# A change to a kernel

A Trainium2 kernel in raw Bass. Each change is traced through the code before it is run; then its result is given, and at the end why.

## The inputs

From the reference program:

~~~python
D_MODEL = 1024
BATCH = 1
SEQ = 512
DEPTH = 2
MIX_WIDTH = D_MODEL
MLA_WIDTH = D_MODEL // 2
SGU_WIDTH = D_MODEL // 4
POOL_WIDTH = D_MODEL // 4
MLA_HEADS = 4
V_HEAD = MLA_WIDTH // MLA_HEADS
QK_NOPE = 64
QK_ROPE = 32
QK_HEAD = QK_NOPE + QK_ROPE
Q_LORA = D_MODEL // 4
KV_LORA = D_MODEL // 8
ROPE_THETA = 10000.0
Q_BLOCK = 128
SGU_HEADS = 4
SGU_HEAD_DIM = SGU_WIDTH // SGU_HEADS
CHUNK = 128
POOL_WINDOWS = (2, 4, 8, 16)
POOL_GROUPS = len(POOL_WINDOWS)
POOL_GROUP_DIM = POOL_WIDTH // POOL_GROUPS
IN_WIDTH = Q_LORA + KV_LORA + QK_ROPE + 2 * SGU_WIDTH + POOL_WIDTH
FFN_HIDDEN = -(-8 * D_MODEL // (3 * 256)) * 256
EPS = 1e-6
N_MIXERS = 3
PLE_DIM = 256
D_FF = 4 * D_MODEL
RMS_EPS = 1e-6
SC_WIDTH = 3
ATTN_HEAD_DIM = 128
ATTN_HEADS_PER_GROUP = D_MODEL // ATTN_HEAD_DIM
DILATED_PATTERNS = ((128, 1), (512, 4), (2048, 16))
N_ATTN_GROUPS = len(DILATED_PATTERNS)
ROPE_THETA_2 = 500000.0
ROPE_DIM = ATTN_HEAD_DIM // 4
D_RNN = 1280
N_LRU_BLOCKS = 10
def setup_inputs(seed=0):
    out = dict(first_inputs(seed))
    for name, value in second_inputs(seed + 1).items():
        if name != "x":
            out[name + "_2"] = value
    return out
def setup_inputs(seed=0):
    import zlib
    import numpy as np
    out = dict(_drawn_inputs(seed))
    spreads = {}
    factors = {'g_mix_norm': 3.517,
     'g_q_lat': 8.0,
     'g_kv_lat': 4.245,
     'g_q_head': 7.304,
     'g_k_head': 7.752,
     'g_sgu_v': 46.781,
     'b_spatial': 34.461,
     'g_out_mla': 19.668,
     'g_out_sgu': 25.855,
     'g_out_pool': 30.512,
     'g_ffn_norm': 6.238,
     'norm_ple_2': 64.0,
     'norm_mix_2': 8.0,
     'norm_mlp_2': 8.0,
     'attn_w_qkv_2': 8.0,
     'attn_w_o_2': 8.0,
     'ple_w_gate_2': 3.58}
    for name, (base, spread) in spreads.items():
        noise = np.random.default_rng([zlib.crc32(name.encode()), seed]).standard_normal(out[name].shape)
        drawn = base * np.exp(spread * noise) if base else spread * noise
        out[name] = __import__('jax').numpy.asarray(drawn.astype(out[name].dtype))
    for name, factor in factors.items():
        out[name] = (out[name] * factor).astype(out[name].dtype)
    return out
~~~

## The kernel

This version passes the check below. Parts that the changes do not touch are left out, as marked.

~~~python
import math
from contextlib import ExitStack, contextmanager
import numpy as np
import concourse.bass as bass
from concourse import mybir
F32 = mybir.dt.float32
F32R = mybir.dt.float32r
BF16 = mybir.dt.bfloat16
I32 = mybir.dt.int32
ACT = mybir.ActivationFunctionType
ALU = mybir.AluOpType
P = 128
T = 512
D = 1024
DT = D // P
Q_LORA, KV_LORA, ROPE = 256, 128, 32
NOPE, QK_HEAD, V_HEAD, HEADS = 64, 96, 128, 4
# ... lines 18 to 21 left out
BATCH_HEADS = 4
# ... lines 23 to 25 left out
EPS = 1e-6
MASKED = -1e30
TOK = T // P
LOW_PIECES = 4
# ... lines 30 to 43 stand in the diff
    "ple":   dict(slabs=5, tiles=11, drains=(2, 2, 2, 2, 2, 2, 2, 3), hidden=0, squares=8, sums=1),
    "attn":  dict(slabs=40, tiles=46, drains=(13, 13, 13, 13, 7, 7, 8, 8), hidden=0, squares=8, sums=1),
    "final": dict(slabs=0, tiles=0, drains=(0, 0, 0, 0, 0, 0, 0, 1), hidden=0, squares=8, sums=1),
}
ORDER = [("mix", 0, "mix_norm"), ("ffn", 0, "ffn_norm"), ("mix", 1, "mix_norm"), ("ffn", 1, "ffn_norm"),
# ... lines 49 to 51 left out
class Phase:
    def __init__(self, kind, layer, gain, before):
        self.kind, self.layer = kind, layer
        self.gain = COLUMN_AT[gain] + layer * DT
        self.slab = before.slab + KINDS[before.kind]["slabs"] if before else 0
        self.tile = before.tile + KINDS[before.kind]["tiles"] if before else 0
        self.hidden = before.hidden + KINDS[before.kind]["hidden"] if before else 0
        self.norm = before.norm + 1 if before else 0
        self.squares = before.squares + KINDS[before.kind]["squares"] if before else 0
        self.sums = before.sums + KINDS[before.kind]["sums"] if before else 0
        self.from_psum = before is not None and before.kind != "ple"
        self.added_up = before.added_up + (DT if before.from_psum else 0) if before else 0
        self.drain = [a + b for a, b in zip(before.drain, KINDS[before.kind]["drains"])] if before else [0] * 8
# ... lines 65 to 75 left out
PAIR_AT = (0, 512, 1024, 1408, PROBS)
EXCHANGE = 384
CEILING = 80.0
def tile_columns(n):
    at = 256 * n if n <= 4 else 1152 + 256 * (n - 5)
# ... lines 81 to 113 left out
def build(nc, a):
    ctx = ExitStack()
    with ctx:
        def sb(name, shape, dt=F32, stack=ctx):
            return stack.enter_context(nc.sbuf_tensor(name, shape, dt))
# ... lines 119 to 129 left out
        wl = sb("w_low", [P, 2, SLAB], F32R)
        rstd = sb("rstd", [P, T])
        rope = sb("rope", [P, 2, T])
        ident = sb("ident", [P, P])
# ... lines 134 to 141 stand in the diff
        with ExitStack() as s:
            hh2 = sb("mlp_high", [P, MLP_HALF, T], F32R, s)
            hl2 = sb("mlp_low", [P, MLP_HALF, T], F32R, s)
            ph = sb("ple_high", [P, 2, T], F32R, s)
            pl = sb("ple_low", [P, 2, T], F32R, s)
            pj = sb("ple_proj", [P, DT, T], F32, s)
        with ExitStack() as s:
            qk1 = sb("qk1", [P, 2 * HEADS, T], F32, s)
            vt1 = sb("v_tok1", [P, TOK, HEADS * V_HEAD], F32, s)
            lath = sb("lat_high", [P, 3, T], F32R, s)
            latl = sb("lat_low", [P, 3, T], F32R, s)
# ... lines 153 to 169 left out
            nar = sb("token_cols", [P, 232], F32, s)
# ... lines 171 to 195 left out
        with ExitStack() as s:
            W = sb("work", [P, 8, T], F32, s)
        with ExitStack() as s:
# ... lines 199 to 201 left out
            own = sb("own_stats", [P, 2, 4, 2, 2], F32, s)
# ... lines 203 to 207 left out
        RSH = 7
# ... lines 209 to 213 left out
        ps = ctx.enter_context(nc.psum_tensor("psum", [P, 8, T], F32))
# ... lines 215 to 217 left out
        slab_done = sem("slab_done")
        tile_done = sem("tile_done")
        drained = [sem(f"drained{b}") for b in range(8)]
# ... lines 221 to 230 left out
        ones_set = sem("ones_set")
        halves_set = sem("halves_set")
# ... lines 233 to 251 left out
        dve_step = sem("dve_step")
# ... lines 253 to 255 left out
        narrow_squares = sem("narrow_squares")
        narrow_summed = sem("narrow_summed")
# ... lines 258 to 270 left out
        head_ready = sem("head_ready")
# ... lines 272 to 311 left out
        def gcol(c, rows=P):
            return cols[0:rows, c:c + 1]
        def tile_end(ph, j):
            slab, tile = ph
            return (tile_done, tile + j // 2 + 1) if j % 2 == 0 else (slab_done, slab + j // 2 + 1)
        def out_run(p):
            return p.slab + KINDS[p.kind]["slabs"] - 4, p.tile + KINDS[p.kind]["tiles"] - 4
# ... lines 319 to 321 left out
            s, t = p.slab + KINDS[p.kind]["slabs"], p.tile + KINDS[p.kind]["tiles"] - (DT - 1)
# ... lines 323 to 352 left out
        def _(sp):
# ... lines 354 to 356 left out
            sp.dma_start(cols[:], a["cols"]).then_inc(const_landed, 16)
# ... lines 358 to 380 left out
            for h in range(2):
                part = slice(h * HALF, (h + 1) * HALF)
                for m in range(DT):
                    sp.wait_ge(out_ready, DT * h + m + 1)
                    sp.dma_start(a["out"][m * P:(m + 1) * P, part], x[:, m, part]).then_inc(out_written, 16)
            sp.wait_ge(out_written, 16 * 2 * DT)
# ... lines 387 to 400 stand in the diff
                s = n % 2
                for q in range(LOW_PIECES):
                    part = slice(q * SLAB // LOW_PIECES, (q + 1) * SLAB // LOW_PIECES)
# ... lines 404 to 429 left out
            def split_run(a, b):
# ... lines 431 to 433 left out
                if a // 2 < b // 2:
                    with pool.Fori(a // 2, b // 2) as i:
                        for s in range(2):
                            pool.wait_ge(slab_done, i * 2 + (s - 1))
# ... lines 438 to 440 left out
            def split_third(p):
                n = p.slab + 8
                pool.wait_ge(slab_done, n - 1)
# ... lines 444 to 493 left out
            def pieces(n, highs, lows):
                s = n % 2
                for q in highs:
# ... lines 497 to 501 left out
                    ins = pool.tensor_scalar(wh[:, s, part], stage[:, s, part], 1.0, 1.0, ALU.mult, ALU.mult)
                    if q == LOW_PIECES - 1:
                        ins.then_inc(high_written, 1)
                for q in lows:
# ... lines 506 to 508 left out
                    ins = pool.tensor_tensor(wl[:, s, part], stage[:, s, part], wh[:, s, part].bitcast(F32), ALU.subtract)
                    if q == LOW_PIECES - 1:
                        ins.then_inc(slab_split, 1)
            def scale_head(H):
                pool.wait_ge(factors_made, H + 1)
                for n in range(2, TILES):
                    at, w = tile_columns(n)
# ... lines 516 to 536 left out
            at = 0
            for p in PHASES:
                if p.kind == "mix":
                    split_run(at, p.slab + 6)
                    at = p.slab + 6
# ... lines 542 to 552 left out
                    at = p.slab + 9
                if p.kind == "attn":
                    for batch in range(2):
                        split_run(at, p.slab + 18 * batch + 19)
                        attention(p, batch)
                        at = p.slab + 18 * batch + 20
            split_run(at, N_SLABS)
        @block.tensor
        def _(pe):
            def triple(out, wa, wb, ra, rb, start, stop):
                pe.matmul(out, wa, ra, start=start, stop=False)
                pe.matmul(out, wa, rb, start=False, stop=False)
                return pe.matmul(out, wb, ra, start=False, stop=stop)
            def blk(s, b):
                return wh[:, s, b * P:(b + 1) * P], wl[:, s, b * P:(b + 1) * P]
            def tiles(t):
                return [t[:, k, :] for k in range(DT)]
# ... lines 570 to 572 left out
            def take(p, b):
                at_least(pe, drained[b], p.drain[b] + used[b])
                used[b] += 1
            def start_phase(p):
                used[:] = [0] * 8
            sums = [0, 0]
# ... lines 579 to 666 left out
            def up(p, j0, slabs, opening):
# ... lines 668 to 714 left out
            def half_sum(h, squares):
                pe.wait_ge(squares_added, sums[0] + squares)
                for c in range(2):
                    at = h * HALF + c * P
# ... lines 719 to 736 left out
            def ple(p):
# ... lines 738 to 740 left out
                for m in range(8):
# ... lines 742 to 744 left out
                    last.then_inc(tile_done if m < 7 else slab_done, 1)
                for j in range(4):
                    pe.wait_ge(slab_split, p.slab + 2 + j)
                    if j == 0:
                        take(p, 0)
                        take(p, 1)
                        for k in range(8):
                            pe.wait_ge(x_low, 8 * p.norm + k + 1)
                            for m in range(2):
                                last = triple(ps[:, m, :], *blk((p.slab + 1) % 2, 2 * k + m), xh[:, k, :], xl[:, k, :],
                                              k == 0, k == 7)
                                if k == 7:
                                    last.then_inc(tile_done if m == 0 else slab_done, 1)
# ... lines 758 to 762 left out
                    for m in range(2):
# ... lines 764 to 767 left out
                        last.then_inc(tile_done if m == 0 else slab_done, 1)
# ... lines 769 to 774 left out
            narrow = [0]
# ... lines 776 to 782 left out
            def narrow_sum(rows, at):
                n = narrow[0]
                pe.wait_ge(narrow_squares, n + 1)
                for c in range(TOK):
                    last = pe.matmul(ps[:, 6, at + c:at + c + 1], W[rows, n % 2, c * P:(c + 1) * P], ones[rows, 0:1],
# ... lines 788 to 799 stand in the diff
                L = p.layer
                s0 = p.slab
                first_slab(p, (0, 1))
# ... lines 803 to 810 left out
                for c in range(TOK):
# ... lines 812 to 814 left out
                    for k in range(8):
# ... lines 816 to 821 left out
                        last = triple(out, ha, la, hb, lb, k == 0, k == 7)
                    last.then_inc(tile_done if c < 3 else slab_done, 1)
                    if c == 1:
                        narrow_sum(slice(64, 96), TOK * 3)
# ... lines 826 to 845 stand in the diff
                           wh[:, s, 12 * P:16 * P], wl[:, s, 12 * P:16 * P], True, True) \
                        .then_inc(tile_done if c < 3 else slab_done, 1)
                    if c in (0, 2):
                        paired_sum(c // 2)
                def input_steps(j, steps):
                    slab = s0 + 4 if j >= 2 else s0 + 5
                    for k in steps:
# ... lines 853 to 857 left out
                        if k == 7:
                            last.then_inc(tile_done if j % 2 == 0 else slab_done, 1)
                def spread(h):
                    b = 7 - h % 2
                    pe.wait_ge(factors_ready, L * HEADS + h + 1)
# ... lines 863 to 966 left out
            def scores(H, k):
# ... lines 968 to 971 left out
                for n in (2 * k, 2 * k + 1):
                    if n < 4:
                        for g in (1, 2):
                            at = (n % 2) * 256 + (g - 1) * P
                            last = pe.matmul(ps[:, k, at:at + P], qk2[:, 4 * g + h, n * P:(n + 1) * P],
                                             qk2[:, 12 + 4 * g + h, n * P:(n + 1) * P], start=True, stop=True)
                    else:
                        i = n - 4
                        at, w = tile_columns(n)
# ... lines 981 to 992 left out
            def turn_pair(H, k):
# ... lines 994 to 1001 left out
                for n in range((PAIR_AT[k + 1] - PAIR_AT[k]) // P):
                    at = PAIR_AT[k] + n * P
# ... lines 1004 to 1023 left out
            def attn(p):
# ... lines 1025 to 1046 left out
                for batch in range(2):
# ... lines 1048 to 1063 left out
                    for g in range(GROUPS):
                        for half in range(2):
# ... lines 1066 to 1073 left out
                            for c in range(TOK):
# ... lines 1075 to 1084 left out
                                for k in range(4):
                                    kk = 4 * half + k
# ... lines 1087 to 1092 left out
                                if half == 1 and c < 3:
                                    last.then_inc(tile_done, 1)
                            last.then_inc(slab_done, 1)
                    for j in range(BATCH_HEADS):
                        H = H0 + j
                        if j < BATCH_HEADS - 1:
# ... lines 1099 to 1106 left out
                            if j == 0:
                                for b in (4, 5):
                                    pe.wait_ge(drained[b], p.drain[b] + used[b])
# ... lines 1110 to 1112 left out
                            if j == 0:
                                for b in (6, 7):
                                    pe.wait_ge(drained[b], p.drain[b] + used[b])
# ... lines 1116 to 1148 left out
                        pe.wait_ge(o_copied, H + 1)
                        plain_slab(p, j0 + 21, (6, 7), rh, rl)
            def final(p):
                take(p, 3)
# ... lines 1153 to 1159 stand in the diff
            for p in PHASES:
                start_phase(p)
                programs[p.kind](p)
        @block.scalar
        def _(act):
# ... lines 1165 to 1186 left out
            def root(b, n, rows=P):
                state["sums"] += 1
                act.wait_ge(summed, state["sums"])
                at_least(act, rstd_ready, state["roots"])
                state["roots"] += 1
                act.activation(W[0:rows, ROOT, :], ps[0:rows, b, :], ACT.Sqrt, scale=1.0 / n,
                               bias=gcol(COLUMN_AT["eps"], rows)).then_inc(drained[b], 1)
# ... lines 1194 to 1197 left out
            def open_first(p):
                for m in range(DT):
                    act.wait_ge(*x_ready(p, None, m))
                    if m % 2:
                        at_least(act, x_low, m - 3)
                        act.activation(ps[:, 6 + m // 2 % 2, :], x[:, m, :], ACT.Copy, scale=gcol(p.gain + m)).then_inc(x_gained, 1)
                    act.activation(xh[:, m, :], x[:, m, :], ACT.Copy, scale=gcol(p.gain + m)).then_inc(x_scaled, 1)
# ... lines 1205 to 1210 left out
            def open_norm(p, before, first_square):
                for m in range(DT):
                    act.wait_ge(*x_ready(p, before, m))
                    act.activation(xh[:, m, :], x[:, m, :], ACT.Copy, scale=gcol(p.gain + m)).then_inc(x_scaled, 1)
# ... lines 1215 to 1288 left out
            def ple_gate(p):
                following = PHASES[PHASES.index(p) + 1]
                if p.layer == 0:
                    act.wait_ge(slab_done, p.slab)
# ... lines 1293 to 1303 left out
            def mix_loads(p):
                act.wait_ge(slab_done, p.slab)
                mix_constants(load, p.layer)
            nsq = [0]
            def narrow_square(src, rows):
                n = nsq[0]
                at_least(act, narrow_summed, n - 1)
                act.activation(W[rows, n % 2, :], src, ACT.Square).then_inc(narrow_squares, 1)
                nsq[0] += 1
            def narrow_root(p, k, dst, src, n):
                act.wait_ge(var_ready, 3 * p.layer + k)
                act.activation(dst, src, ACT.Sqrt, scale=1.0 / n, bias=col("eps")).then_inc(var_root, 1)
            def mix(p):
                L = p.layer
                if L:
                    mix_loads(p)
                every, rot = slice(0, P), slice(64, 96)
                for j in range(3):
                    act.wait_ge(*tile_end((p.slab, p.tile), j))
                    narrow_square(ps[:, j, :], every)
                    gain = COLUMN_AT["q_lat"] + 2 * L + j if j < 2 else COLUMN_AT["kv_lat"] + L
# ... lines 1325 to 1327 left out
                act.wait_ge(*tile_end((p.slab, p.tile), 3))
# ... lines 1329 to 1333 left out
                for c in range(TOK):
                    if c % 2 == 0:
                        act.wait_ge(*((tile_done, p.tile + 4) if c < 2 else (slab_done, p.slab + 3)))
                    ins = act.activation(W[:, 5, 0:256], ps[:, 4 + c // 2, (c % 2) * 256:(c % 2) * 256 + 256], ACT.Square,
                                         accum_out=nar[:, 64 + c:65 + c])
                    if c < TOK - 1:
                        step(ins)
                    else:
                        ins.then_inc(sgu_squares, 1)
# ... lines 1343 to 1357 stand in the diff
                        half = slice(NOPE * e, NOPE * (e + 1))
                        ins = act.activation(qk1[0:NOPE, 2 * (2 * j + e) + 1, :], ps[half, 2 + j, :], ACT.Copy,
                                             scale=cols[half, gain:gain + 1])
# ... lines 1361 to 1367 stand in the diff
                    act.wait_ge(gate_ready, L * 2 + 2)
                    square_tiles([u[:, 0, :], u[:, 1, :]])
                def pool_scaled():
                    for f in range(2):
                        act.wait_ge(z_done, L * 4 + 1 + f)
                        act.activation(po[:, f, :], ps[:, 2 + f, :], ACT.Copy, scale=col("pool_scale", 2 * L + f)) \
                            .then_inc(drained[2 + f], 1)
                    for f in range(2):
                        act.wait_ge(drained[2 + f], p.drain[2 + f] + 4)
# ... lines 1377 to 1381 left out
                for t in range(steps + 2):
# ... lines 1383 to 1389 left out
                    if t >= 2:
# ... lines 1391 to 1393 left out
                        if i == 0:
                            at_least(act, values_done, L * HEADS + h)
                        act.activation(pt1[:, 0:i + 1, i * P:(i + 1) * P],
                                       ps[:, 6 + r % 2, 0:(i + 1) * P].rearrange("p (k q) -> p k q", q=P), ACT.Copy) \
                            .then_inc(drained[6 + r % 2], 1)
                        if i == 1 and h >= 1:
                            o_copy(p, h - 1)
# ... lines 1401 to 1410 stand in the diff
                split_after(p, 7, mix_high[0:4], [o1[:, h, :] for h in range(HEADS)])
            def o_copy(p, h):
                act.wait_ge(values_done, p.layer * HEADS + h + 1)
                act.activation(o1[:, h, :], ps[:, h % 2, :], ACT.Copy).then_inc(drained[h % 2], 1)
            def split_after(p, n, dsts, srcs):
                for k, (dst, src) in enumerate(zip(dsts, srcs)):
                    act.wait_ge(scaled, DT * p.layer + n - 3 + k + 1)
                    split_tile(dst, src)
            def attn(p):
                act.wait_ge(phase_landed, state["landed"])
                act.activation(mask2[:], mask_landing[:, 0:4 * P], ACT.Copy).then_inc(mask_ready, 1)
                act.activation(turn[:], mask_landing[:, 4 * P:], ACT.Copy).then_inc(mask_ready, 1)
                act.wait_ge(mask_ready, 2)
                def exponential(H, n):
                    at, w = tile_columns(n)
# ... lines 1426 to 1429 left out
                    act.activation(tile, tile, ACT.Exp, scale=-1.0, bias=stat_of[:, 0:1], accum_out=stat_of[:, 1:2]).then_inc(tile_exp, 1)
# ... lines 1431 to 1433 left out
                def copy_turned(H, k):
# ... lines 1435 to 1437 left out
                    act.activation(pt2[:, k, 0:w], ps[:, 4 + k % 2, 0:w], ACT.Copy).then_inc(pair_copied[k], 1)
                for batch in range(2):
                    t0 = p.tile + 21 * batch + 12
                    s0 = p.slab + 18 * batch + 12
                    H0 = BATCH_HEADS * batch
                    for g in range(GROUPS):
# ... lines 1444 to 1446 left out
                        for c in range(TOK):
                            if (g, c) == (2, 3):
                                stats_exponential(H0)
                            act.wait_ge(*((tile_done, t0 + 3 * g + c + 1) if c < 3 else (slab_done, s0 + 2 * g + 2)))
                            if batch == 0:
                                act.wait_ge(drained[6], p.drain[6] + 1)
                            elif g == 0:
                                act.wait_ge(pair_valued, PAIRS * H0)
                            at = 4 + c if g else 8 + c
                            act.activation(v2(g, c), ps[:, 4 + c, :], ACT.Copy, scale=stat[:, at:at + 1]).then_inc(drained[4 + c], 1)
# ... lines 1457 to 1501 left out
        def _(dve):
# ... lines 1503 to 1603 left out
            def mlp(p):
# ... lines 1605 to 1607 left out
                for half in range(2):
                    h0, t0, s0 = p.hidden + 16 * half, p.tile + 15 * half, p.slab + 16 * half
# ... lines 1610 to 1657 left out
            def last_gates(p, following, run, fn0):
# ... lines 1659 to 1669 left out
                def add_square(n):
# ... lines 1671 to 1677 left out
                    else:
                        dve.wait_ge(squares_added, k)
                        tt(acc, acc, src, ALU.add).then_inc(squares_added, 1)
                    state["sq"] += 1
                    state["added"] += 1
                for n, (m, part, b) in enumerate(LAST_TILES):
                    if n < 6:
                        dve.wait_ge(*tile_end(run, m))
# ... lines 1686 to 1696 left out
                    tt(x[:, m, part], ps[:, b, part], x[:, m, part], ALU.add).then_inc(x_updated, 1)
# ... lines 1698 to 1707 left out
            def ple(p):
# ... lines 1709 to 1715 left out
                for m in range(DT + 1):
                    if m < DT:
                        dve.wait_ge(*tile_end(run, m))
                        tt(ps[:, m, :], ps[:, m, :], rstd[:], ALU.mult).then_inc(gate_scaled, 1)
                    if m >= 1:
# ... lines 1721 to 1723 left out
                        tt(ps[:, k, :], ps[:, k, :], x[:, k, :], ALU.add).then_inc(x_updated, 1)
# ... lines 1725 to 1727 left out
                        accumulate_sum(following, p, m - 3)
            def rotate(tile, r0, signal):
                rows = slice(r0, r0 + ROPE)
                step(dve.stream_shuffle(W[rows, RSH, :], tile[rows, :], [(i + 16) % 32 for i in range(32)]))
# ... lines 1732 to 1737 stand in the diff
                dve.tensor_copy(dst, ps[:, b, :].rearrange("p (c q) -> p c q", q=q)[:, :, 0]).then_inc(drained[b], 1)
                dve.wait_ge(drained[b], p.drain[b] + 1)
            def apply(tile, gain, rs, n_signal=scaled):
                rows = tile.shape[0]
                return dve.scalar_tensor_tensor(out=tile, in0=tile, scalar=cols[0:rows, gain:gain + 1], in1=rs,
                                                op0=ALU.mult, op1=ALU.mult)
            def mix(p):
                L = p.layer
                sb0 = split_base_mix(p)
                d = p.drain
# ... lines 1748 to 1752 left out
                def low_of_latent(j):
                    gain = COLUMN_AT["q_lat"] + 2 * L + j if j < 2 else COLUMN_AT["kv_lat"] + L
# ... lines 1755 to 1768 left out
                dve.sem_inc(split_low, 3)
                if L == 0:
                    signed_tables()
                dve.wait_ge(kr_raw, L + 1)
# ... lines 1773 to 1779 stand in the diff
                step(tt(nar[:, 24:28], sl[:, 0:4], sl[:, 4:8], ALU.add))
                step(tt(nar[:, 24:28], nar[:, 24:28], r2, ALU.mult))
                dve.scalar_tensor_tensor(out=nar[:, 28:32], in0=sl[:, 8:12], scalar=float(Q_LORA // KV_LORA), in1=r2,
                                         op0=ALU.mult, op1=ALU.mult).then_inc(var_ready, 1)
                step(tt(sl[:, 12:16], sl[:, 12:16], r2, ALU.mult))
                dve.wait_ge(sgu_squares, L + 1)
                tt(nar[:, 68:72], nar[:, 64:68], r2, ALU.mult).then_inc(var_ready, 1)
                dve.wait_ge(var_root, 3 * L + 1)
                step(dve.reciprocal(nar[:, 40:48], nar[:, 32:40]))
                for e in range(2):
                    tt(nar[:, 48 + 4 * e:52 + 4 * e], nar[:, 40 + 4 * e:44 + 4 * e], r, ALU.mult).then_inc(cols_ready, 1) \
# ... lines 1791 to 1797 left out
                for c in range(TOK):
                    b = 4 + c // 2
                    ins = dve.scalar_tensor_tensor(out=vs[:, c, :], in0=ps[:, b, (c % 2) * 256:(c % 2) * 256 + 256],
                                                   scalar=nar[:, 80 + c:81 + c], in1=gsv[:], op0=ALU.mult, op1=ALU.mult)
                    if c % 2:
                        ins.then_inc(drained[b], 1)
                tt(spat[:], spat[:], tri[:].rearrange("p (a q) -> p a q", a=1).to_broadcast([P, 4, P]), ALU.mult) \
# ... lines 1805 to 1815 stand in the diff
                tt(by_head(nar[:, 104:120]), by_head(nar[:, 104:120]), over_heads(sl[:, 12:16]), ALU.add).then_inc(var_ready, 1)
                dve.wait_ge(var_root, 3 * L + 3)
                step(dve.reciprocal(nar[:, 152:184], nar[:, 120:152]))
                dve.scalar_tensor_tensor(out=by_head(nar[:, 184:200]), in0=by_head(nar[:, 152:168]), scalar=QK_HEAD ** -0.5,
                                         in1=over_heads(nar[:, 48:52]), op0=ALU.mult, op1=ALU.mult).then_inc(cols_ready, 1)
                step(tt(by_head(nar[:, 200:216]), by_head(nar[:, 168:184]), over_heads(nar[:, 52:56]), ALU.mult))
                step(tt(by_head(nar[:, 216:232]), by_head(nar[:, 168:184]), over_heads(r), ALU.mult))
                for h in range(HEADS):
                    rep = pt1[:, h, 0:TOK * QK_HEAD].rearrange("p (c m) -> p c m", m=QK_HEAD)
                    for lo, hi, at in ((0, NOPE, 200), (NOPE, QK_HEAD, 216)):
                        src = nar[:, at + 4 * h:at + 4 * h + 4].rearrange("p (c a) -> p c a", a=1).to_broadcast([P, TOK, hi - lo])
# ... lines 1827 to 1833 stand in the diff
                    dve.wait_ge(factors_spread, L * HEADS + h + 1)
# ... lines 1835 to 1841 stand in the diff
                    dve.wait_ge(z_done, L * 4 + f + 3)
                    z = ps[:, 2 + f, :].rearrange("p (c q) -> p c q", q=P)
                    step(tt(z, z, bsp[:, f:f + 1, :].to_broadcast([P, TOK, P]), ALU.add))
# ... lines 1845 to 1850 left out
                def mean_square(b, n):
                    state["sums"] += 1
                    dve.wait_ge(summed, state["sums"])
                    dve.tensor_scalar(mean_of(b), ps[:, b, 0:TOK], 1.0 / n, EPS, ALU.mult, ALU.add).then_inc(mean_ready, 1)
                    dve.wait_ge(mean_ready, 3 * L + b - 1)
                    dve.sem_inc(drained[b], 1)
                def scale_out(b, tiles, gain):
                    dve.wait_ge(norm_spread, 3 * L + b - 1)
                    for n, tile in enumerate(tiles):
                        apply(tile, gain + n, ps[:, b, :]).then_inc(scaled, 1)
# ... lines 1861 to 1872 left out
                gates, pools, heads = [u[:, 0, :], u[:, 1, :]], [po[:, 0, :], po[:, 1, :]], [o1[:, h, :] for h in range(HEADS)]
# ... lines 1874 to 1877 left out
                for t in range(steps + 1):
                    if t < steps:
# ... lines 1880 to 1885 left out
                        dve.tensor_tensor_reduce(out=W[:, t % 3, 0:n], in0=ps[:, 4 + t % 2, 0:n], in1=diag[:, T - n:T], scale=1.0,
                                                 scalar=-3e38, op0=ALU.add, op1=ALU.max, accum_out=mx).then_inc(drained[4 + t % 2], 1)
# ... lines 1888 to 1913 left out
            def attn(p):
                d = p.drain
                rows = slice(0, ROPE)
# ... lines 1917 to 1926 left out
                def evict(part, n, b, scr, drained_at):
                    straight, crossed = scr
                    tile, rotated = qk2[:, 12 * part + n, :], qk2[rows, 12 * part + n, :]
                    came, kept = orders(part, n // BATCH_HEADS)
# ... lines 1931 to 1942 left out
                def mask_tile(H, n):
                    at, w = tile_columns(n)
# ... lines 1945 to 1985 left out
                for batch in range(2):
                    t0, s0 = p.tile + 21 * batch, p.slab + 18 * batch
                    for part in range(2):
                        for n in range(12):
                            at = 12 * part + n
# ... lines 1991 to 2062 left out
INPUTS = ("wstream", "cols", "x", "positions", "p", "spatial", "b_spatial", "w_pool", "g_sgu",
          "ident", "tri", "inv_count", "diag", "mask2")
def slab_of_two(w):
    return w.reshape(8, P, 256).transpose(1, 0, 2).reshape(P, SLAB)
def slabs_of_columns(w):
# ... lines 2068 to 2073 stand in the diff
    for l in range(2):
        w = i["w_in"][l]
        q, kv, r = Q_LORA, Q_LORA + KV_LORA, Q_LORA + KV_LORA + ROPE
        mix = [slab_of_two(w[:, 0:q]),
               slab_of_two(np.concatenate([w[:, q:kv], w[:, kv - 64:kv + 64]], 1)),
               slab_of_two(w[:, r + 256:r + 512])]
# ... lines 2080 to 2086 stand in the diff
        mix += [small.reshape(P, SLAB), slab_of_two(w[:, r + 512:r + 768]), slab_of_two(w[:, r:r + 256])]
        mix += slabs_of_columns(i["w_out"][l])
        ffn = [s for pair in zip(slabs_of_columns(i["w_gate"][l]), slabs_of_columns(i["w_up"][l])) for s in pair]
        block1 += mix + ffn + slabs_of_rows(i["w_down"][l])
# ... lines 2091 to 2093 left out
        for half in range(2):
# ... lines 2095 to 2104 left out
        for part in range(2):
# ... lines 2106 to 2114 left out
def columns(i):
    def tiles(v):
        return np.asarray(v).reshape(-1, P).T
    def padded(v):
        return np.concatenate([v, np.zeros((2, P - QK_HEAD), np.float32)], 1).T
    row = np.arange(P)
    half = ROPE // 2
    f1 = (np.float32(1.0) / (10000.0 ** (np.arange(half) / half)).astype(np.float32)).astype(np.float32)
    f2 = (500000.0 ** (-2.0 * np.arange(half) / ROPE)).astype(np.float32)
# ... lines 2124 to 2130 stand in the diff
                 norm_ple_2=tiles(i["norm_ple_2"]), norm_final=tiles(i["norm_final_2"]), conv=tiles(i["sc_w_conv_2"][0]),
                 eps=np.full((P, 1), EPS, np.float32), half_pi=np.full((P, 1), math.pi / 2, np.float32),
                 inv_freq=inv_freq[:, None], sign=sign[:, None])
    for name, n in COLUMNS:
        assert parts[name].shape == (P, n), (name, parts[name].shape)
    return np.concatenate([parts[name] for name, _ in COLUMNS], 1)
# ... lines 2137 to 2150 left out
    return dict(ident=np.eye(P, dtype=np.float32), tri=(q <= k).astype(np.float32), inv_count=inv_count, diag=diag, mask2=mask2)
# ... lines 2152 to 2172 left out
~~~

## The check

Each version is built for the chip and then run in the instruction-level simulator with its race detector on. The run must end, and the outputs must be finite and agree with the reference within bounds. A version can fail by a data race, a semaphore race, a deadlock, NaN or inf, wrong values, a read of memory that it has not written, or a refusal by the build. The simulator fills memory that was never written with NaN and refuses most reads of bytes that still belong to an earlier tile.

## Change 1, to the kernel above

~~~diff
--- before.py
+++ after.py
@@ -30,14 +30,14 @@
 HALF = T // 2
 LAST_TILES = [(m, slice(0, T), m) for m in range(6)] + \
     [(m, slice(h * HALF, (h + 1) * HALF), (6 if h == 0 else 0) + m - 6) for h in range(2) for m in (6, 7)]
-COLUMNS = [("mix_norm", 16), ("ffn_norm", 16), ("q_lat", 4), ("kv_lat", 2), ("q_head", 2), ("k_head", 2), ("k_nope", 2),
+COLUMNS = [("mix_norm", 16), ("ffn_norm", 16), ("q_lat", 4), ("kv_lat", 2), ("q_head", 2), ("k_head", 2), ("k_nope", 2), ("q_nope", 2),
            ("out_mla", 8), ("out_sgu", 4), ("out_pool", 4), ("pool_scale", 4),
            ("norm_mix_2", 16), ("norm_mlp_2", 16), ("norm_ple_2", 16), ("norm_final", 8), ("conv", 24),
            ("eps", 1), ("half_pi", 1), ("inv_freq", 1), ("sign", 1)]
 COLUMN_AT = {name: sum(n for _, n in COLUMNS[:i]) for i, (name, _) in enumerate(COLUMNS)}
 N_COLUMNS = sum(n for _, n in COLUMNS)
 KINDS = {
-    "mix":   dict(slabs=10, tiles=20, drains=(7, 7, 8, 8, 14, 12, 14, 12), hidden=0, squares=16, sums=4),
+    "mix":   dict(slabs=10, tiles=19, drains=(7, 6, 8, 8, 14, 12, 14, 12), hidden=0, squares=16, sums=4),
     "ffn":   dict(slabs=33, tiles=29, drains=(12, 12, 12, 12, 1, 1, 1, 2), hidden=22, squares=8, sums=1),
     "conv":  dict(slabs=16, tiles=16, drains=(5, 5, 5, 5, 5, 5, 1, 2), hidden=8, squares=8, sums=1),
     "mlp":   dict(slabs=32, tiles=30, drains=(10, 10, 10, 10, 2, 2, 2, 3), hidden=32, squares=8, sums=1),
@@ -134,8 +134,9 @@
         ones = sb("ones", [P, P])
         cols = sb("cols_sb", [P, N_COLUMNS])
         stat = sb("stat", [P, 24])
-        halves = sb("halves", [P, 16])
-        power = halves[:, 4:4 + TOK]
+        selectors = sb("selectors", [P, 16])
+        quarters, halves = selectors[:, 0:2], selectors[:, 2:4]
+        power = selectors[:, 4:4 + TOK]
         with ExitStack() as s:
             hh1 = sb("ffn_high", [P, FFN_TILES, T], F32R, s)
             hl1 = sb("ffn_low", [P, FFN_TILES, T], F32R, s)
@@ -387,14 +388,12 @@
         @block.gpsimd
         def _(pool):
             pool.memset(ones[:], 1.0).then_inc(ones_set, 1)
-            for e in range(2):
-                for h in range(2):
-                    if (e, h) == (0, 0):
-                        pool.wait_ge(ones_set, 1)
-                    else:
-                        pool.wait_ge(halves_set, 2 * e + h)
-                    pool.memset(halves[64 * h:64 * h + 64, e:e + 1], float(e == h)).then_inc(halves_set, 1)
-            pool.wait_ge(halves_set, 4)
+            pool.wait_ge(ones_set, 1)
+            pool.memset(selectors[:], 0.0).then_inc(halves_set, 1)
+            for n, (rows, c) in enumerate(((slice(0, 96), 0), (slice(96, P), 1), (slice(0, 64), 2), (slice(64, P), 3))):
+                pool.wait_ge(halves_set, n + 1)
+                pool.memset(selectors[rows, c:c + 1], 1.0).then_inc(halves_set, 1)
+            pool.wait_ge(halves_set, 5)
             pool.memset(power, -0.5).then_inc(power_set, 1)
             pool.wait_ge(power_set, 1)
             def split_pieces(n):
@@ -788,12 +787,22 @@
                                      start=True, stop=True)
                 last.then_inc(narrow_summed, 1)
                 narrow[0] += 1
+            def heads_sum(j):
+                n = narrow[0]
+                pe.wait_ge(narrow_squares, n + 1)
+                at, apart = ((0, 32), (4, 4), (12, 24))[j]
+                sums_of = ps[:, 6, at:at + 2 * apart].rearrange("p (e x) -> p x e", x=apart)
+                for c in range(TOK):
+                    last = pe.matmul(sums_of[:, c], W[:, n % 2, c * P:(c + 1) * P], halves if j == 1 else quarters,
+                                     start=True, stop=True)
+                last.then_inc(narrow_summed, 1)
+                narrow[0] += 1
             def paired_sum(j):
                 n = narrow[0]
                 pe.wait_ge(narrow_squares, n + 1)
                 sums_of = ps[:, 6, 16 + 2 * TOK * j:16 + 2 * TOK * (j + 1)].rearrange("p (e c) -> p c e", c=TOK)
                 for c in range(TOK):
-                    last = pe.matmul(sums_of[:, c], W[:, n % 2, c * P:(c + 1) * P], halves[:, 0:2], start=True, stop=True)
+                    last = pe.matmul(sums_of[:, c], W[:, n % 2, c * P:(c + 1) * P], halves, start=True, stop=True)
                 last.then_inc(narrow_summed, 1)
                 narrow[0] += 1
             def mix(p):
@@ -826,20 +835,20 @@
                 s = (s0 + 3) % 2
                 pe.wait_ge(slab_split, s0 + 4)
                 pe.wait_ge(split_low, split_base_mix(p) + 3)
-                for h in range(HEADS):
-                    take(p, h % 2)
+                for j in range(3):
+                    take(p, j % 2)
                     for kk in range(2):
-                        last = triple(ps[:, h % 2, :], *blk(s, 2 * h + kk), lath[:, kk, :], latl[:, kk, :], kk == 0, kk == 1)
+                        last = triple(ps[:, j % 2, :], *blk(s, 2 * j + kk), lath[:, kk, :], latl[:, kk, :], kk == 0, kk == 1)
                     last.then_inc(tile_done, 1)
-                    if h == 1:
+                    if j == 1:
                         take(p, 6)
-                    if h >= 1:
-                        narrow_sum(slice(0, QK_HEAD), TOK * (h - 1))
+                    if j >= 1:
+                        heads_sum(j - 1)
                 for j in range(HEADS // 2):
                     take(p, 2 + j)
                     triple(ps[:, 2 + j, :], *blk(s, 8 + j), lath[:, 2, :], latl[:, 2, :], True, True).then_inc(tile_done, 1)
                     if j == 0:
-                        narrow_sum(slice(0, QK_HEAD), TOK * 3)
+                        heads_sum(2)
                 for c in range(TOK):
                     take(p, 4 + c % 2)
                     triple(ps[:, 4 + c % 2, :], lath[:, 2, c * P:(c + 1) * P], latl[:, 2, c * P:(c + 1) * P],
@@ -1153,7 +1162,7 @@
                 half_sum(1, 10)
                 half_turn(1)
             pe.wait_ge(ones_set, 1)
-            pe.wait_ge(halves_set, 4)
+            pe.wait_ge(halves_set, 5)
             for _ in range(18):
                 pe.matmul(ps[:, 0, 0:P], ones[:], ones[:], start=True, stop=True)
             programs = dict(mix=mix, ffn=ffn, conv=conv, mlp=mlp, ple=ple, attn=attn, final=final)
@@ -1343,15 +1352,20 @@
                 narrow_root(p, 1, nar[:, 32:40], nar[:, 24:32], Q_LORA)
                 narrow_root(p, 2, nar[:, 72:76], nar[:, 68:72], 256)
                 t0 = p.tile + 5
-                rows = slice(0, QK_HEAD)
-                for h in range(HEADS):
-                    act.wait_ge(tile_done, t0 + h + 1)
-                    narrow_square(ps[rows, h % 2, :], rows)
-                    gain = COLUMN_AT["q_head"] + L
-                    act.activation(qk1[rows, 2 * h, :], ps[rows, h % 2, :], ACT.Copy, scale=cols[rows, gain:gain + 1]) \
-                        .then_inc(drained[h % 2], 1)
+                for j in range(3):
+                    act.wait_ge(tile_done, t0 + j + 1)
+                    narrow_square(ps[:, j % 2, :], every)
+                    if j == 1:
+                        gain = COLUMN_AT["q_nope"] + L
+                        for e in range(2):
+                            half = slice(NOPE * e, NOPE * (e + 1))
+                            ins = act.activation(qk1[0:NOPE, 2 * (1 + e), :], ps[half, 1, :], ACT.Copy, scale=cols[half, gain:gain + 1])
+                        ins.then_inc(drained[1], 1)
+                    else:
+                        act.activation(qk1[:, 0 if j == 0 else 6, :], ps[:, 0, :], ACT.Copy, scale=gcol(COLUMN_AT["q_head"] + L)) \
+                            .then_inc(drained[0], 1)
                 for j in range(HEADS // 2):
-                    act.wait_ge(tile_done, t0 + HEADS + j + 1)
+                    act.wait_ge(tile_done, t0 + 3 + j + 1)
                     narrow_square(ps[:, 2 + j, :], every)
                     gain = COLUMN_AT["k_nope"] + L
                     for e in range(2):
@@ -1361,7 +1375,7 @@
                     ins.then_inc(drained[2 + j], 1)
                 act.wait_ge(cols_ready, 2 * L + 1)
                 for c in range(TOK):
-                    act.wait_ge(*((tile_done, t0 + 6 + c + 1) if c < 3 else (slab_done, p.slab + 4)))
+                    act.wait_ge(*((tile_done, t0 + 5 + c + 1) if c < 3 else (slab_done, p.slab + 4)))
                     act.activation(vt1[:, c, :], ps[:, 4 + c % 2, :], ACT.Copy, scale=nar[:, 52 + c:53 + c]).then_inc(drained[4 + c % 2], 1)
                 narrow_root(p, 3, nar[:, 120:152], nar[:, 88:120], QK_HEAD)
                 def gate_squares():
@@ -1401,10 +1415,10 @@
                     if t in between:
                         between[t]()
                 for h in range(HEADS - 1):
-                    act.wait_ge(drained[h % 2], p.drain[h % 2] + 4 + h // 2 + 1)
+                    act.wait_ge(drained[h % 2], p.drain[h % 2] + 4 - h % 2 + h // 2 + 1)
                     square_tiles([o1[:, h, :]])
                 o_copy(p, HEADS - 1)
-                act.wait_ge(drained[1], p.drain[1] + 6)
+                act.wait_ge(drained[1], p.drain[1] + 5)
                 square_tiles([o1[:, HEADS - 1, :]])
                 split_after(p, 5, mix_high[4:6], [u[:, 0, :], u[:, 1, :]])
                 state["sums"] += 3
@@ -1732,6 +1746,16 @@
                 step(tt(W[rows, RSH, :], W[rows, RSH, :], rope[rows, 1, :], ALU.mult))
                 step(tt(tile[rows, :], tile[rows, :], rope[rows, 0, :], ALU.mult))
                 tt(tile[rows, :], W[rows, RSH, :], tile[rows, :], ALU.add).then_inc(signal, 1)
+            def rotate_pair(own, heads, own_kept, others_kept):
+                rows, tile = slice(64, P), qk1[:, 2 * own, :]
+                dve.wait_ge(drained[0], own_kept)
+                step(dve.stream_shuffle(W[rows, RSH, :], tile[rows, :], [(i + 16) % 32 for i in range(32)]))
+                step(tt(W[rows, RSH, :], W[rows, RSH, :], rope[rows, 1, :], ALU.mult))
+                step(tt(tile[rows, :], tile[rows, :], rope[rows, 0, :], ALU.mult))
+                dve.wait_ge(drained[1], others_kept)
+                for h in sorted(heads):
+                    came = slice(64, 96) if h == own else slice(96, P)
+                    tt(qk1[64:96, 2 * h, :], W[came, RSH, :], tile[came, :], ALU.add).then_inc(head_ready, 1)
             def columns_of_rstd(p, b, dst):
                 dve.wait_ge(rstd_turned, (2 if p.kind == "attn" else p.layer) + 1)
                 q = 64 if p.kind == "attn" else P
@@ -1773,7 +1797,7 @@
                 rotate(kr, 64, kr_done)
                 dve.wait_ge(kr_done, L + 1)
                 dve.sem_inc(drained[3], 1)
-                dve.wait_ge(narrow_summed, 10 * L + 4)
+                dve.wait_ge(narrow_summed, 9 * L + 4)
                 sl = nar[:, 8:24]
                 dve.tensor_copy(sl, ps[:, 6, 0:16]).then_inc(drained[6], 1)
                 dve.wait_ge(drained[6], d[6] + 2)
@@ -1805,11 +1829,12 @@
                     .then_inc(sgu_norm, 1)
                 for h in range(HEADS):
                     dve.tensor_copy(qk1[64:96, 2 * h + 1, :], kr[64:96, :])
-                for h in range(HEADS):
-                    dve.wait_ge(drained[h % 2], d[h % 2] + 2 + h // 2)
-                    rotate(qk1[:, 2 * h, :], 64, head_ready)
-                    dve.wait_ge(head_ready, L * HEADS + h + 1)
-                dve.wait_ge(narrow_summed, 10 * L + 10)
+                rotate_pair(0, (0, 1), d[0] + 2, d[1] + 2)
+                rotate_pair(3, (3, 2), d[0] + 3, d[1] + 2)
+                dve.wait_ge(head_ready, L * HEADS + HEADS)
+                dve.wait_ge(narrow_summed, 9 * L + 9)
+                step(dve.tensor_copy(nar[:, 92:100], ps[:, 6, 32:40]))
+                step(tt(ps[:, 6, 4:12], ps[:, 6, 4:12], nar[:, 92:100], ALU.add))
                 step(tt(by_head(nar[:, 88:104]), by_head(ps[:, 6, 0:16]), over_heads(nar[:, 56:60]), ALU.mult))
                 tt(by_head(nar[:, 104:120]), by_head(ps[:, 6, 16:32]), over_heads(nar[:, 60:64]), ALU.mult).then_inc(drained[6], 1)
                 dve.wait_ge(drained[6], d[6] + 3)
@@ -1827,7 +1852,7 @@
                         ins = dve.tensor_copy(rep[:, :, lo:hi], src)
                     ins.then_inc(factors_ready, 1)
                 for f in range(2):
-                    dve.wait_ge(*tile_end((p.slab + 4, p.tile + 14), f))
+                    dve.wait_ge(*tile_end((p.slab + 4, p.tile + 13), f))
                     tt(pin[:, f, 16:], ps[:, 2 + f, :], rstd[:], ALU.mult).then_inc(drained[2 + f], 1)
                 for h in range(HEADS):
                     b = 7 - h % 2
@@ -1835,7 +1860,7 @@
                     tt(qk1[0:QK_HEAD, 2 * h + 1, :], qk1[0:QK_HEAD, 2 * h + 1, :], ps[0:QK_HEAD, b, :], ALU.mult) \
                         .then_inc(drained[b], 1)
                 def u_input(j):
-                    dve.wait_ge(*tile_end((p.slab + 5, p.tile + 15), j))
+                    dve.wait_ge(*tile_end((p.slab + 5, p.tile + 14), j))
                     tt(u[:, j, :], ps[:, j, :], rstd[:], ALU.mult).then_inc(drained[j], 1)
                 def gate(f):
                     dve.wait_ge(drained[f], d[f] + 4)
@@ -2068,6 +2093,7 @@
     return [slab_of_two(w[:, c:c + 256]) for c in range(0, w.shape[1], 256)]
 def slabs_of_rows(w):
     return [w[r:r + 256].reshape(2, P, D).transpose(1, 0, 2).reshape(P, SLAB) for r in range(0, w.shape[0], 256)]
+Q_PLACES = (((0, 0), (0, 64)), ((1, 0), (0, 96)), ((1, 64), (2, 96)), ((2, 0), (2, 64)))
 def weight_stream(i):
     out = []
     block1 = []
@@ -2080,7 +2106,9 @@
         small = np.zeros((P, BLOCKS, P), w.dtype)
         for h in range(HEADS):
             for kk in range(2):
-                small[:, 2 * h + kk, 0:QK_HEAD] = i["w_q_up"][l, kk * P:(kk + 1) * P, h * QK_HEAD:(h + 1) * QK_HEAD]
+                up = i["w_q_up"][l, kk * P:(kk + 1) * P, h * QK_HEAD:(h + 1) * QK_HEAD]
+                for part, (j, at) in ((up[:, :NOPE], Q_PLACES[h][0]), (up[:, NOPE:], Q_PLACES[h][1])):
+                    small[:, 2 * j + kk, at:at + part.shape[1]] = part
             c = h * (NOPE + V_HEAD)
             small[:, 8 + h // 2, NOPE * (h % 2):NOPE * (h % 2 + 1)] = i["w_kv_up"][l, :, c:c + NOPE]
             small[:, 12 + h, :] = i["w_kv_up"][l, :, c + NOPE:c + NOPE + V_HEAD]
@@ -2124,7 +2152,8 @@
     inv_freq = np.where(row < 64, f2[row % half], f1[row % half]).astype(np.float32)
     sign = np.where(row % ROPE < half, -1.0, 1.0).astype(np.float32)
     parts = dict(mix_norm=tiles(i["g_mix_norm"]), ffn_norm=tiles(i["g_ffn_norm"]), q_lat=tiles(i["g_q_lat"]),
-                 kv_lat=tiles(i["g_kv_lat"]), q_head=padded(i["g_q_head"]), k_head=padded(i["g_k_head"]),
+                 kv_lat=tiles(i["g_kv_lat"]), q_head=np.concatenate([i["g_q_head"], i["g_q_head"][:, NOPE:]], 1).T,
+                 q_nope=np.concatenate([i["g_q_head"][:, 0:NOPE]] * 2, 1).T, k_head=padded(i["g_k_head"]),
                  k_nope=np.concatenate([i["g_k_head"][:, 0:NOPE]] * 2, 1).T,
                  out_mla=tiles(i["g_out_mla"]), out_sgu=tiles(i["g_out_sgu"]), out_pool=tiles(i["g_out_pool"]),
                  pool_scale=tiles(i["pool_scale"]), norm_mix_2=tiles(i["norm_mix_2"]), norm_mlp_2=tiles(i["norm_mlp_2"]),
~~~

### Trace

1. The diff in order.
- COLUMNS: new `q_nope`, 2 columns. KINDS mix: tiles 20→19, bank 1 drains 7→6.
- `halves` becomes `selectors` [P,16], with views `quarters` (0:2), `halves` (2:4), `power` (4:8).
- Pool memsets: zero fill plus four ones, `halves_set` reaches 5.
- PE: new `heads_sum`; `paired_sum` uses the view; four head tiles become three on banks 0,1,0; warm-up wait is 5.
- ACT: three query tiles, changed `tile_done` offsets, `o1` square waits lowered for odd heads.
- DVE: new `rotate_pair`; `narrow_summed` 10L→9L; add of bank 6 columns 32:40; `tile_end` bases 14→13 and 15→14.
- Host: `Q_PLACES`, weight packing, gains.

2. Packing. Head 0: tile 0 rows 0:96. Head 1: nope in tile 1 rows 0:64, rope in tile 0 rows 96:128. Head 2: nope in tile 1 rows 64:128, rope in tile 2 rows 96:128. Head 3: tile 2 rows 0:96. Blocks `2 * j + kk` run 0..5, inside the eight free blocks. Gain `q_head` is 64+32+32 = 128 rows, rope gains at 64:96 and 96:128; `q_nope` repeats the 64. The column assert (P, 2) holds for both. Two more fp32 columns are 8 bytes.

3. Selectors. The zero memset increments to 1; the trips wait 1,2,3,4 and set 0:96 c0, 96:128 c1, 0:64 c2, 64:128 c3, ending at 5. Pool waits 5 before `power`, and PE waits 5 before any selector use. All bytes 0:4 are written before reading.

4. `heads_sum` columns. j=0: at 0, apart 32, so c writes columns c and 32+c: head 0 in 0:4, head 1 rope in 32:36. j=1 with `halves`: 4:8 and 8:12, nope of heads 1 and 2. j=2: at 12, apart 24: head 3 in 12:16, head 2 rope in 36:40. DVE copies 32:40 to `nar[:, 92:100]` and adds it to 4:12, which aligns heads 1 and 2. Every matmul starts and stops alone, so cleared has_written bits in bank 6 cost nothing. The copied `nar` columns are then overwritten by the `88:104` product, each op under `step`. The add has one PSUM tensor input and one SBUF input, which respects the limit of one PSUM input on VectorE in the Trainium skill's PSUM page.

5. Narrow counts. Per layer 4 latent squares + 3 heads + 2 pairs = 9. DVE waits 9L+4 and 9L+9; ACT's `nsq` and PE's `narrow` both rise by 9. Layer 1 starts at n=9 in slot 1, and both sides use n % 2. The parity agrees.

6. `tile_done` counts. Latents and SGU give 5; heads 6,7,8; k tiles 9,10; values c=0..2 give 11,12,13, c=3 gives the slab. ACT waits t0+1..3, t0+4..5, t0+6..8 with t0 = tile+5: equal. Pool input base 13 waits tile+14; u base 14 waits tile+15; the four out tiles end at 19. `out_run` takes 19−4 = 15. Consistent.

7. Rotation. `rotate_pair(0, (0, 1), ...)` waits drained[0] at d[0]+2: latent is 1, j=0 is 2. Shuffle on rows 64:128 stays inside 32-row groups. Head 1's add reads `W[96:128]` and `tile[96:128]`, same quadrant, writes `qk1[64:96, 2, :]`; ACT wrote only 0:64 there. The second pair waits d[0]+3 for tile 6. Head increments are four, matching the final wait.

8. Is there a hazard between pairs? The second shuffle writes `W[64:128, RSH]` after adds that read it, with no wait on `head_ready` between. The dependency is a write after reads on VectorE alone. The Trainium skill's VectorE page says the next op does not start until the pipe is empty, and warns only that a read after a write is unsafe. The inputs of the earlier add are consumed by then, so the values survive; whether the detector objects is not decided by printed lines.

9. Now bank 1's drain counts through the phase, because its total fell. Before: latent d+1, heads 1 and 3 d+2 and d+3, `u_input(1)` d+4, o_copy(1) d+5, o_copy(3) d+6, a last one d+7. After: latent d+1, tile 1 d+2, `u_input(1)` d+3, o_copy(1) d+4, o_copy(3) d+5, a last one d+6. The changed ACT waits agree: `4 - h % 2 + h // 2 + 1` gives d+4 for h=1, and the last is d+5.

10. Which waits on bank 1 were not lowered? `gate(f)` still opens with `dve.wait_ge(drained[f], d[f] + 4)`. For f=0 the count after `u_input(0)` is latent 1 + two query tiles + 1 = 4, satisfied. For f=1 it is only 3. This wait used to be met by DVE's own `u_input(1)`; now its fourth increment is ACT's `o_copy(p, 1)`.

11. When does o_copy(1) come? ACT issues it in its loop under `if i == 1 and h >= 1`, so at h=2, i=1, after waiting `values_done` L·HEADS+2. That needs probabilities of head 1, and ACT's later score steps, all of which need DVE's `tensor_tensor_reduce` in DVE's own loop. DVE executes waits in order, so a gate(1) placed before those steps halts the reductions, hence PE's values, hence o_copy(1): a cycle.

12. A second arm: ACT's `gate_squares` waits `gate_ready, L * 2 + 2`, which needs gate(1) on DVE. It is run from `between[t]` inside the same ACT loop. If its t comes before the trip that issues o_copy(1) (about r=9 for four query blocks per head, t=11), ACT waits for DVE while DVE waits for ACT. The table of `between` and DVE's calls of `gate` are left out, so the exact t is not fixed. Only a placement of both late in the loop would escape, and the extra wait would then be harmless.

13. Remaining places: `take(p, 1)` for head 1's values uses used[1]=3, met by d+3. Later phases take drain totals 7 and 6. No further mismatch.

14. Weighing: packing, sums, tile counts and rotation agree. The unlowered `d[f] + 4` on bank 1 is certain to be one too high, in layer 0 already, and makes DVE wait for a head output that depends on DVE. The same-engine reuse of the shuffle scratch is a lesser doubt. The forecast is a hang in the first mix phase.

Verdict before the run: it deadlocks (chance of passing: 12 in 100).

### Result

The version failed with a data race.

~~~text
RaceCondition: Single-core race (core 0)
WRITE(work) without proper synchronization with prior op READ(work) which is DVE instruction #61, but this WRITE is only synchronized with DVE instructions through #60.
Prior Instruction I-10241 : DVE TensorTensor wait:S[drained1]>=2 out=[dt.float32@qk1_set+262144:[[4096, 32], [1, 512]]] in=[dt.float32@work_set+265728:[[4096, 32], [1, 512]], dt.float32@qk1_set+262144:[[4096, 32], [1, 512]]] op=AluOpType.add  update:S[head_ready]++1
Current Instruction I-10244 : DVE StreamShuffle wait:S[drained0]>=3 out=[dt.float32@work_set+265728:[[4096, 64], [1, 512]]] in=[dt.float32@qk1_set+265216:[[4096, 64], [1, 512]]] mask=(16, 17, 18, 19, 20, 21, 22, 23, 24, 25, 26, 27, 28, 29, 30, 31, 0, 1, 2, 3, 4, 5, 6, 7, 8, 9, 10, 11, 12, 13, 14, 15)  update:S[dve_step]++1
~~~

## Trying a fix

The prior READ, DVE #61, is head 0's add in `rotate_pair(0, (0, 1), ...)`, with drained1>=2. Its first input is scratch W[64:96, RSH]. The current WRITE is the shuffle of `rotate_pair(3, (3, 2), ...)`, with drained0>=3, into W[64:128, RSH]. The DVE has waited only through #60. Step 8 saw this pair but let it pass. The removed loop waited on `head_ready` after every rotation; the change kept only the final wait. The second shuffle must wait for both adds, so for L * HEADS + 2. Between the calls is the one place where the scratch is reused. The same bookkeeping slipped in `gate(f)`: bank 1 now has one latent, one query tile and one u drain, three in all, yet the wait asks d[1] + 4 (step 10).

~~~diff
--- before.py
+++ after.py
@@ -1831,4 +1831,5 @@
                     dve.tensor_copy(qk1[64:96, 2 * h + 1, :], kr[64:96, :])
                 rotate_pair(0, (0, 1), d[0] + 2, d[1] + 2)
+                dve.wait_ge(head_ready, L * HEADS + 2)
                 rotate_pair(3, (3, 2), d[0] + 3, d[1] + 2)
                 dve.wait_ge(head_ready, L * HEADS + HEADS)
@@ -1864,5 +1865,5 @@
                     tt(u[:, j, :], ps[:, j, :], rstd[:], ALU.mult).then_inc(drained[j], 1)
                 def gate(f):
-                    dve.wait_ge(drained[f], d[f] + 4)
+                    dve.wait_ge(drained[f], d[f] + 4 - f)
                     dve.wait_ge(z_done, L * 4 + f + 3)
                     z = ps[:, 2 + f, :].rearrange("p (c q) -> p c q", q=P)
~~~

The first pair's two adds bring `head_ready` to L * HEADS + 2 before the second shuffle issues, so both scratch reads are ordered and the wait can always be met. `gate(1)` now counts exactly the drains through `u_input(1)`, and `gate(0)` still counts four. No increment or space total changes. The remaining risk is a left-out line that still assumes four query tiles, or another unordered access that the early stop hid. Chance of passing: 80 in 100.

The patched version passed the check.

The run confirms the named race as the fault; the patched version was not run on a chip. The new wait orders the second shuffle after both adds that read the scratch. "The one place where the scratch is reused" is too strong: `rotate(kr, 64, kr_done)` uses it too, behind the wait on `kr_done`. No run tested the `gate(f)` hunk alone, so its need is not proven, though its count is right.

## Why change 1 failed

Queue order on DVE does not order a write after a read for the check; a wait or an explicit drain must. The rule comes from the message. Before the change, the old loop's `dve.wait_ge(head_ready, L * HEADS + h + 1)` after every `rotate` supplied it. The `drained[0]` wait in `rotate_pair` waits for ACT's query copies and says nothing about DVE's adds.

On the chip (not run), the skill's model of held instructions protects the reuse. The head 1 add reads first from quadrant 3 and the shuffle from quadrant 2, so the shuffle is held until earlier instructions finish. By that model only the checker objects.

The trace in hindsight. Step 8 found the exact pair and judged that "the values survive", leaving the detector open. The VectorE page adds that a next op that is not held starts earlier, so the empty pipe alone proved nothing; the quadrants had to be compared. The removed `head_ready` wait, and the `step` around nearly every dependent DVE operation, showed that this code orders DVE against itself by semaphore.

Steps 10 to 14 made a hang the finding. The count in step 10 holds, but the cycle was never shown: the calls of `gate` and the table `between` are left out. Step 12 admitted an escape, in which `o_copy(p, 1)` supplies the fourth increment in time. Step 14 still forecast the hang, and ranked the scratch reuse, the fault that the check reported, as "a lesser doubt". The patched version corrects the count as well, so its pass does not tell whether the old number would have hung.

To carry over. When per-item operations on shared scratch are regrouped into a helper called twice, list the waits removed with the old loop and check that each write of the second call to the scratch is ordered after every read of those bytes by the first call, even on one VectorE queue. A count that looks one too high, where a later increment can still supply the missing one, is a hang only once the placement of the waiting and incrementing calls is shown to close a cycle.
